# A change to a kernel

A Trainium2 kernel in Tile. Each change is traced through the code before it is run; then its result is given, and at the end why.

## The inputs

From the reference program:

~~~python
D_MODEL = 1024
BATCH = 1
SEQ = 512
DEPTH = 1
ATTN_HEAD_DIM = 64
ATTN_Q_HEADS = 16
ATTN_KV_HEADS = 2
ATTN_GROUP = ATTN_Q_HEADS // ATTN_KV_HEADS
ATTN_WIDTH = ATTN_Q_HEADS * ATTN_HEAD_DIM
ATTN_KV_WIDTH = ATTN_KV_HEADS * ATTN_HEAD_DIM
WINDOW = 128
ATTN_BLOCK = 128
HGRN_EXPAND = 128
HGRN_HEADS = D_MODEL // HGRN_EXPAND
HGRN_K = HGRN_EXPAND
HGRN_V = D_MODEL // HGRN_HEADS
HGRN_KEY_WIDTH = HGRN_HEADS * HGRN_K
HGRN_WIDTH = HGRN_HEADS * HGRN_V
CHUNK = 64
FFN_HIDDEN = -(-(8 * D_MODEL) // (3 * 256)) * 256
EPS = 1e-6
NEG_INF = -1e30
IN_SPLITS = (ATTN_WIDTH, ATTN_KV_WIDTH, ATTN_KV_WIDTH,
             HGRN_KEY_WIDTH, HGRN_KEY_WIDTH, HGRN_WIDTH, HGRN_WIDTH,
             D_MODEL, D_MODEL)
IN_WIDTH = sum(IN_SPLITS)
kernel_name = "hybrid_swa_sink_hgrn2_gated_block"
_drawn_inputs = setup_inputs
def setup_inputs(seed: int = 0) -> dict:
    key = jax.random.key(seed)
    ks = jax.random.split(key, 20)
    D, F = D_MODEL, FFN_HIDDEN
    nrm = lambda k, shape, fan_in: jax.random.normal(k, shape, jnp.float32) * fan_in ** -0.5
    gain = lambda k, shape: 1.0 + 0.05 * jax.random.normal(k, shape, jnp.float32)
    return {
        "x": jax.random.normal(ks[0], (BATCH, SEQ, D), jnp.float32),
        "norm_mix_g": gain(ks[1], (DEPTH, D)),
        "w_in": nrm(ks[2], (DEPTH, D, IN_WIDTH), D),
        "b_in": 0.01 * jax.random.normal(ks[3], (DEPTH, IN_WIDTH), jnp.float32),
        "attn_sinks": 0.5 * jax.random.normal(ks[4], (DEPTH, ATTN_Q_HEADS), jnp.float32),
        "hgrn_lb_logits": gain(ks[5], (DEPTH + 1, HGRN_KEY_WIDTH)),
        "hgrn_norm_g": gain(ks[6], (DEPTH, HGRN_WIDTH)),
        "w_branch_attn": nrm(ks[7], (DEPTH, ATTN_WIDTH, D), ATTN_WIDTH),
        "w_branch_hgrn": nrm(ks[8], (DEPTH, HGRN_WIDTH, D), HGRN_WIDTH),
        "w_out": nrm(ks[9], (DEPTH, D, D), D),
        "norm_ffn_g": gain(ks[10], (DEPTH, D)),
        "w_ffn_gate": nrm(ks[11], (DEPTH, D, F), D),
        "w_ffn_up": nrm(ks[12], (DEPTH, D, F), D),
        "w_ffn_down": nrm(ks[13], (DEPTH, F, D), F),
        "norm_final_g": gain(ks[14], (D,)),
    }
def setup_inputs(seed=0):
    import zlib
    import numpy as np
    out = dict(_drawn_inputs(seed))
    spreads = {}
    factors = {'b_in': 5.456, 'attn_sinks': 8.0, 'hgrn_lb_logits': 8.0, 'hgrn_norm_g': 3.5}
    for name, (base, spread) in spreads.items():
        noise = np.random.default_rng([zlib.crc32(name.encode()), seed]).standard_normal(out[name].shape)
        drawn = base * np.exp(spread * noise) if base else spread * noise
        out[name] = __import__('jax').numpy.asarray(drawn.astype(out[name].dtype))
    for name, factor in factors.items():
        out[name] = (out[name] * factor).astype(out[name].dtype)
    return out
~~~

## The kernel

This version passes the check below. Parts that the changes do not touch are left out, as marked.

~~~python
from contextlib import ExitStack, nullcontext
import concourse.bass as bass
import concourse.tile as tile
from concourse import mybir
from concourse._compat import with_exitstack
from concourse.masks import make_identity
F32 = mybir.dt.float32
F32R = mybir.dt.float32r
U32 = mybir.dt.uint32
AF = mybir.ActivationFunctionType
ALU = mybir.AluOpType
AX = mybir.AxisListType
P = 128
S = 512
NT = S // P
D = 1024
KD = D // P
HID = 2816
NF = HID // P
EPS = 1e-6
NEG = -1e30
C_K, C_V, C_HQ, C_HF, C_HI, C_HG, C_GA, C_GB = (
    1024, 1152, 1280, 2304, 3328, 4352, 5376, 6400)
NP = NF // 2
TAIL_P = 2
WARM = 28
AHEAD = 2
CST_PAD, TOP_PAD = 192, 480
class Weights:
    def __init__(self, nc, pool, units):
        self.nc, self.pool = nc, pool
        self.units = units
        self.raw = {}
        self.grans = []
        for u, (kind, *_rest) in enumerate(units):
            self.grans += [(u, kind, 0), (u, kind, 1)]
        self.ready = {}
        self.done = 0
        self.pos = 0
    def load(self, u):
        if u >= len(self.units) or u in self.raw:
            return
        kind, w, c0 = self.units[u]
        t = self.pool.tile([P, 2048], F32, tag="raw", bufs=2, name=f"raw{u}")
        if kind in ("r1", "r2"):
            self.nc.sync.dma_start(
                t.rearrange("p (f n) -> p f n", f=2),
                w[c0 * P:(c0 + 2) * P, :].rearrange("(f p) n -> p f n", p=P))
        elif kind == "n":
            k0, n0 = c0
            self.nc.sync.dma_start(
                t.rearrange("p (k n) -> p k n", k=4),
                w[k0 * P:(k0 + 4) * P, n0:n0 + 512].rearrange("(k p) n -> p k n", p=P))
        else:
            self.nc.sync.dma_start(
                t.rearrange("p (k n) -> p k n", k=KD),
                w[:, c0:c0 + 256].rearrange("(k p) n -> p k n", p=P))
        self.raw[u] = t
    def load_half(self, u, half):
        kind, w, c0 = self.units[u]
        if u not in self.raw:
            self.raw[u] = self.pool.tile([P, 2048], F32, tag="raw", bufs=2, name=f"raw{u}")
        self.nc.sync.dma_start(
            self.raw[u].rearrange("p (k n) -> p k n", k=KD)[:, :, half * P:half * P + P],
            w[:, c0 + half * P:c0 + half * P + P].rearrange("(k p) n -> p k n", p=P))
    def split(self, i, pool=None, bufs=3, high=None, low=None, low_after=None):
        u, kind, half = self.grans[i]
        self.load(u)
        if u:
            self.load(u + 1)
        nc, raw = self.nc, self.raw[u]
        if kind == "c":
            src = raw.rearrange("p (k n) -> p k n", k=KD)[:, :, half * P:(half + 1) * P]
            shape = dict(k=KD)
        else:
            n = 256 if kind == "k" else 512
            src = raw[:, half * 1024:(half + 1) * 1024].rearrange("p (k n) -> p k n", n=n)
            shape = dict(n=n)
        size = 1024
        if kind in ("r1", "r2"):
            self.sums(kind, half, raw)
            if kind == "r1" and not half:
                src, size = src[:, 0:1, :], 512
        pool = pool or self.pool
        h = pool.tile([P, 1024], F32R, tag="wh", bufs=bufs, name=f"wh{i}")
        l = pool.tile([P, 1024], F32R, tag="wl", bufs=bufs, name=f"wl{i}")
        hv = h[:, 0:size].rearrange("p (k n) -> p k n", **shape)
        lv = l[:, 0:size].rearrange("p (k n) -> p k n", **shape)
        if high is None:
            nc.scalar.activation(hv, src, AF.Copy)
        else:
            high.tensor_copy(hv, src)
        with low_after or nullcontext():
            (low or nc.vector).tensor_tensor(lv, src, hv.bitcast(F32), ALU.subtract)
        self.ready[i] = (hv, lv)
        self.done = i + 1
    def sums(self, kind, half, raw):
        b11, b12, b21, b22 = (raw[:, 512 * i:512 * i + 512] for i in range(4))
        add = lambda o, i0, i1: self.nc.vector.tensor_tensor(o, i0, i1, ALU.add)
        if kind == "r1":
            if not half:
                add(b11, b11, b12)
        elif not half:
            add(b12, b12, b22)
        else:
            add(b22, b11, b12)
            add(b21, b21, b22)
    def get(self, limit=None):
        i = self.pos
        self.pos += 1
        last = min(i + AHEAD, len(self.grans) - 1 if limit is None else limit)
        while self.done <= last:
            self.split(self.done)
        return self.ready.pop(i)
@with_exitstack
def block_kernel(ctx: ExitStack, tc: tile.TileContext, x, norm_mix_g, w_in, b_in,
                 attn_sinks, hgrn_lb_logits, hgrn_norm_g, w_branch_attn, w_branch_hgrn,
                 w_out, norm_ffn_g, w_ffn_gate, w_ffn_up, w_ffn_down, norm_final_g, out):
    nc = tc.nc
    dve, pool_e, pe = nc.vector, nc.gpsimd, nc.tensor
    tables = dict(last=None)
    def raw_ins(ins):
        return getattr(ins, "ins", ins)
    def act(out_, in_, func, **kw):
        if func not in (AF.Sigmoid, AF.Exp, AF.Ln):
            return nc.scalar.activation(out_, in_, func, **kw)
        if tables["last"] is None:
            ins = nc.scalar.activation(out_, in_, func, **kw)
        else:
            with tc.issue_after(tables["last"]):
                ins = nc.scalar.activation(out_, in_, func, **kw)
        tables["last"] = raw_ins(ins)
        return ins
    tt, stt = dve.tensor_tensor, dve.scalar_tensor_tensor
    x2, out2 = x[0], out[0]
    w_in, w_ba, w_bh, w_out = w_in[0], w_branch_attn[0], w_branch_hgrn[0], w_out[0]
    w_g, w_u, w_d = w_ffn_gate[0], w_ffn_up[0], w_ffn_down[0]
    def newpool(name, side, space=None):
        kw = dict(space=space) if space is not None else {}
        kw["reuse_waits"] = "tile"
        return tc.alloc_tile_pool(name=name, bufs=1, side=side, **kw)
    units = [("c", w_in, C_K), ("c", w_in, 0)]
    for p in range(1, 4):
        units += [("c", w_in, 256 * p), ("c", w_in, C_GA + 256 * (p - 1))]
    units += [("c", w_in, C_GA + 768)]
    for p in range(4):
        units += [("k", w_in, C_HI + 256 * p), ("c", w_in, C_HF + 256 * p),
                  ("c", w_in, C_HQ + 256 * p), ("c", w_in, C_HG + 256 * p)]
    for p in range(4):
        units += [("c", w_ba, 256 * p)]
    units += [("c", w_in, C_GB), ("c", w_in, C_GB + 256)]
    for p in range(4):
        units += [("c", w_bh, 256 * p)]
        if p < 2:
            units += [("c", w_in, C_GB + 512 + 256 * p)]
    units += [("n", w_out, (k0, n0)) for n0 in (0, 512) for k0 in (0, 4)]
    ffn = []
    for p in range(NP):
        ffn += [("g", p)] + ([("d", p - 1)] if 0 < p < NP - 1 else []) + [("u", p)]
    ffn += [("d", NP - 2), ("d", NP - 1)]
    for kind, p in ffn:
        units += [("r1", w_d, 2 * p) if kind == "d" else
                  ("c", w_g if kind == "g" else w_u, 256 * p)]
    units += [("r2", w_d, 2 * p) for p in range(NP)]
    cst = newpool("cst", "left")
    cst.tile([P, CST_PAD // 4], F32, name="pad")
    top = newpool("top", "right")
    top.tile([P, TOP_PAD // 4], F32, name="toppad")
    wpool = newpool("w", "left")
    upool = newpool("u", "left")
    W = Weights(nc, wpool, units)
    ident = cst.tile([P, P], F32, name="ident")
    make_identity(nc, ident)
    ones = cst.tile([P, P], F32, name="ones")
    dve.memset(ones, 1.0)
    neghalf = cst.tile([P, 16], F32, name="neghalf")
    dve.memset(neghalf, -0.5)
    low = cst.tile([P, P], F32, name="low")
    pool_e.affine_select(low, ones, pattern=[[-1, P]], compare_op=ALU.is_ge, fill=0.0,
                         base=0, channel_multiplier=1)
    up = cst.tile([P, P], F32, name="up")
    pool_e.affine_select(up, ones, pattern=[[1, P]], compare_op=ALU.is_ge, fill=0.0,
                         base=0, channel_multiplier=-1)
    low_m = low.bitcast(U32).unsqueeze(1).broadcast_to([P, NT, P])
    up_m = up.bitcast(U32).unsqueeze(1).broadcast_to([P, NT, P])
    uh = upool.tile([P, KD, S], F32R, name="uh")
    ul = upool.tile([P, KD, S], F32R, name="ul")
    hib = upool.tile([P, D], F32, name="hib")
    reset = upool.tile([P, S], F32, name="reset")
# ... lines 190 to 193 left out
    def ps1(shape, name):
        return psum.tile(shape, F32, tag="s1", bufs=3, name=name)
    def ps2(shape, name):
        return psum.tile(shape, F32, tag="s2", bufs=1, name=name)
    def psb(shape, name):
        return psum.tile(shape, F32, tag="big", bufs=3, name=name)
    xt = spool.tile([P, NT, D], F32, name="xt")
    rows = spool.tile([90, P], F32, name="rows")
    grow = spool.tile([8, P], F32, name="grow")
    def asrows(v):
        return v.rearrange("a (r c) -> (a r) c", c=P)
    def load_x(t):
        nc.sync.dma_start(xt[:, t, :], x2[t * P:(t + 1) * P, :])
    nc.scalar.dma_start(grow, asrows(norm_mix_g))
    load_x(0)
# ... lines 209 to 214 left out
    W.load_half(1, 1)
    nc.sync.dma_start(rows[0:58, :], asrows(b_in))
    nc.sync.dma_start(rows[58:66, :], asrows(norm_ffn_g))
    nc.sync.dma_start(rows[66:74, :], asrows(hgrn_norm_g))
    nc.sync.dma_start(rows[74:90, :], asrows(hgrn_lb_logits))
    sinks = cst.tile([P, 16], F32, name="sinks")
    nc.sync.dma_start(sinks, attn_sinks.broadcast_to([P, 16]))
    nc.sync.dma_start(hib, b_in[0:1, C_HI:C_HI + D].broadcast_to([P, D]))
    pg = psb([P, P], "pg")
    for _ in range(WARM):
        pe.transpose(pg, ident, ident)
    prm = cst.tile([P, 90], F32, name="prm")
    g_mix = cst.tile([P, 8], F32, name="g_mix")
    def rms_scale(dst, ssq, n, tmp):
        dve.tensor_scalar(tmp, ssq, 1.0 / n, EPS, ALU.mult, ALU.add)
        pool_e.tensor_tensor(dst, tmp, neghalf[:, 0:tmp.shape[-1]], ALU.pow)
    ssq = spool.tile([P, NT], F32, name="ssq")
    rstd = spool.tile([P, NT], F32, name="rstd")
    def normalize(t):
        junk = spool.tile([P, D], F32, tag="junk", bufs=2, name="junk")
        act(junk, xt[:, t, :], AF.Square, accum_out=ssq[:, t:t + 1])
        rms_scale(rstd[:, t:t + 1], ssq[:, t:t + 1], D, ssq[:, t:t + 1])
        return raw_ins(dve.tensor_scalar(xt[:, t, :], xt[:, t, :], rstd[:, t:t + 1], None,
                                         ALU.mult))
    def transposed(half):
        xs = [ps1([P, 2, 256], "xs") for _ in range(3)] + [ps2([P, 4, 256], "xs")]
        views = [xs[j % 4][:, j // 4, :] for j in range(KD)]
        for t2 in range(2):
            t = 2 * half + t2
            if half == 0:
                normalize(t)
            for j in range(KD):
                pe.transpose(views[j][:, t2 * P:t2 * P + P], xt[:, t, j * P:(j + 1) * P],
                             ident)
        return views, xs[3][:, 2, 0:90]
    def split_u(half, views):
        hs = slice(half * 256, half * 256 + 256)
        for j in range(KD):
            ins = act(uh[:, j, hs], views[j], AF.Copy, scale=g_mix[:, j:j + 1])
            ins2 = stt(ul[:, j, hs], views[j], g_mix[:, j:j + 1], uh.bitcast(F32)[:, j, hs],
                ALU.mult, ALU.subtract)
        return raw_ins(ins), raw_ins(ins2)
    def project_half(ps, w, half):
        (wh, wl), hs = w, slice(half * 256, half * 256 + 256)
        for k in range(KD):
            pe.matmul(ps[:, hs], wh[:, k, :], uh[:, k, hs], start=k == 0, stop=False)
            pe.matmul(ps[:, hs], wh[:, k, :], ul[:, k, hs], start=False, stop=False)
        for k in range(KD):
            pe.matmul(ps[:, hs], wl[:, k, :], uh[:, k, hs], start=False, stop=k == KD - 1)
    pe.transpose(pg[:, 0:8], grow, ident[0:8, 0:8])
    copied = raw_ins(act(g_mix, pg[:, 0:8], AF.Copy))
    views, _ = transposed(0)
    W.split(0)
    with tc.issue_after(copied):
        W.split(1, low=pool_e)
    after_h, after_l = split_u(0, views)
    with tc.issue_after(after_h):
        for t in (2, 3):
            scaled_x = normalize(t)
    views, pp = transposed(1)
    psk, psv0 = psb([P, S], "ps_k"), psb([P, S], "ps_v")
    w0, w1 = W.get(limit=1), W.get(limit=1)
    project_half(psk, w0, 0)
    project_half(psv0, w1, 0)
    split_u(1, views)
    pe.transpose(pp, rows, ident[0:90, 0:90])
    dve.tensor_copy(prm, pp)
    with tc.issue_after(after_l):
        W.split(2, high=dve, low_after=tc.issue_after(scaled_x))
    w2 = W.get(limit=2)
    psq0 = ps1([P, S], "ps_q0")
    project_half(psq0, w2, 0)
    project_half(psk, w0, 1)
    project_half(psv0, w1, 1)
    project_half(psq0, w2, 1)
    g_ffn, g_hn, lg0, lg1 = prm[:, 58:66], prm[:, 66:74], prm[:, 74:82], prm[:, 82:90]
    sink8 = cst.tile([P, 16], F32, name="sink8")
    dve.tensor_scalar(sink8, sinks, 8.0, None, ALU.mult)
    spool.release()
    gpool = newpool("gates", "left")
    ypool = newpool("y", "right")
    h0 = newpool("h0", "right")
    h1 = newpool("h1", "right")
    ap = newpool("attn", "right")
    m1 = gpool.tile([P, KD, S], F32, name="m1")
    yh = ypool.tile([P, KD, S], F32R, tag="h", name="yh")
    yl = ypool.tile([P, KD, S], F32R, tag="l", name="yl")
    lb = cst.tile([P, 8], F32, name="lb")
    omlb = cst.tile([P, 8], F32, name="omlb")
    nhfb = cst.tile([P, 8], F32, name="nhfb")
    def lower_bounds():
        lmx = h1.tile([P, 8], F32, name="lmx")
        le = h1.tile([P, 16], F32, name="le")
        lsum = h1.tile([P, 8], F32, name="lsum")
        tt(lmx, lg0, lg1, ALU.max)
        tt(le[:, 0:8], lg0, lmx, ALU.subtract)
        tt(le[:, 8:16], lg1, lmx, ALU.subtract)
        act(le, le, AF.Exp)
        tt(lsum, le[:, 0:8], le[:, 8:16], ALU.add)
        dve.reciprocal(lsum, lsum)
        tt(lb, le[:, 0:8], lsum, ALU.mult)
        dve.tensor_scalar(omlb, lb, -1.0, 1.0, ALU.mult, ALU.add)
        dve.tensor_scalar(nhfb, prm[:, C_HF // P:C_HF // P + 8], -1.0, None, ALU.mult)
    def bias(col):
        return prm[:, col // P:col // P + 1]
    def mm3(ps, wh, wl, ah, al):
        for k in range(KD):
            pe.matmul(ps, wh[:, k, :], ah[:, k, :], start=k == 0, stop=False)
            pe.matmul(ps, wh[:, k, :], al[:, k, :], start=False, stop=False)
            pe.matmul(ps, wl[:, k, :], ah[:, k, :], start=False, stop=k == KD - 1)
            if k in (2, 5):
                yield
    def mm3n(ps, ah, al, t, wh, wl, k0, first, last, nk=4):
        ts = slice(t * P, (t + 1) * P)
        for k in range(nk):
            pe.matmul(ps, ah[:, k0 + k, ts], wh[:, k, :], start=first and k == 0, stop=False)
            pe.matmul(ps, ah[:, k0 + k, ts], wl[:, k, :], start=False, stop=False)
            pe.matmul(ps, al[:, k0 + k, ts], wh[:, k, :], start=False,
                      stop=last and k == nk - 1)
    def project(evac, ah=uh, al=ul):
        wh, wl = W.get()
        ps = psb([P, S], "ps_big")
        yield from mm3(ps, wh, wl, ah, al)
        evac(ps)
        yield
    khh = [ap.tile([P, S], F32R, name=f"khh{g}") for g in range(2)]
    kll = [ap.tile([P, S], F32R, name=f"kll{g}") for g in range(2)]
    vhl = [ap.tile([P, NT, P], F32R, name=f"vhl{g}") for g in range(2)]
# ... lines 343 to 345 left out
        for half in range(2):
            hs = slice(half * 64, half * 64 + 64)
            act(khh[g][hs], psk[gs], AF.Identity, bias=bk[gs])
        for half in range(2):
            stt(kll[g][half * 64:half * 64 + 64], psk[gs], bk[gs], khh[g].bitcast(F32)[gs],
                ALU.add, ALU.subtract)
    vT = ap.tile([P, 2, S], F32, tag="yq", bufs=1, name="vT")[:, 0, :]
    act(vT, psv0, AF.Identity, bias=bias(C_V))
    def values():
        psv = ps1([P, NT, P], "psv")
        for n in range(NT):
            pe.transpose(psv[:, n, :], vT[:, n * P:(n + 1) * P], ident)
        for g in range(2):
            gs = slice(g * 64, g * 64 + 64)
            act(vhl[g][:, :, 0:64], psv[:, :, gs], AF.Copy)
            tt(vhl[g][:, :, 64:128], psv[:, :, gs], vhl[g].bitcast(F32)[:, :, 0:64],
               ALU.subtract)
    qsts = {}
    def evac_q(c):
        def go(ps):
            bq = bias(c)
            for par in range(2):
                q = ap.tile([P, S], F32R, tag="q", bufs=8, name="qst")
                rs = slice(par * 64, par * 64 + 64)
                ot = slice(64 - par * 64, 128 - par * 64)
                act(q[rs], ps[rs], AF.Identity, bias=bq[rs])
                stt(q[ot], ps[rs], bq[rs], q.bitcast(F32)[rs], ALU.add, ALU.subtract)
                qsts[c // 64 + par] = q
        return go
    def evac_ga(j):
        def go(ps):
            act(m1[:, j, :], ps, AF.Identity, bias=bias(C_GA + P * j))
        return go
    yqs, sts, terms_of = {}, {}, {}
    def scores(i, n):
# ... lines 381 to 391 left out
        st = ap.tile([P, 4, 129], F32, tag="S", bufs=2, name="st")
# ... lines 393 to 398 left out
        mx = ap.tile([P, 4], F32, tag="mx", bufs=2, name="mx")
        dve.tensor_reduce(mx, st, AX.X, ALU.max)
        dve.tensor_scalar(mx, mx, -0.125, None, ALU.mult)
        sm = ap.tile([P, 4], F32, tag="sm", bufs=2, name="sm")
# ... lines 403 to 409 left out
    def probs(i, n):
# ... lines 411 to 414 left out
        ph = ap.tile([P, 4, P], F32R, tag="ph", bufs=2, name="ph")
        pl = ap.tile([P, 4, P], F32R, tag="pl", bufs=2, name="pl")
# ... lines 417 to 420 left out
        else:
            cur, prev = [], []
            for nm, src in (("h", ph), ("l", pl)):
                c = ap.tile([P, 4, P], F32R, tag="c" + nm, bufs=1, name="c" + nm)
# ... lines 425 to 427 left out
                v = ap.tile([P, 4, P], F32R, tag="v" + nm, bufs=1, name="v" + nm)
# ... lines 429 to 435 left out
    def outputs(i, n):
        g = i // 2
        ns = slice(n * P, (n + 1) * P)
        if n == 0:
            yqs[i] = ap.tile([P, 2, S], F32, tag="yq", bufs=1, name="yq")
# ... lines 441 to 445 left out
        lo = ap.tile([64, 4, P], F32, tag="lo", bufs=1, name="lo")
# ... lines 447 to 455 left out
    def open_hgrn():
        ap.release()
        pools["o"] = newpool("o", "left")
        pools["h"] = newpool("h2", "right")
        pools["of"] = pools["o"].tile([P, KD, S], F32, name="of")
        pools["aT"] = [pools["h"].tile([P, NT, P], F32, name=f"aT{i}") for i in range(2)]
        for a in pools["aT"]:
            pool_e.memset(a, 0.0)
    def v8(z):
        return z.rearrange("p (n c) -> p n c", c=64)
    def v42(z):
        return z.rearrange("p (s two c) -> p s two c", two=2, c=64)
    hd_state = [dict() for _ in range(8)]
    vals = {}
    def T(tag, shape=(P, S), bufs=1, pool=None):
        return (pool or pools["h"]).tile(list(shape), F32, tag=tag, bufs=bufs, name=tag)
    def evac_f(hd):
        def go(ps):
            z = hd_state[hd]
            z["sn"], z["lf"] = T("sn", bufs=2, pool=h0), T("lf", bufs=4, pool=h1)
            act(z["lf"], ps, AF.Sigmoid, bias=bias(C_HF + P * hd))
            act(z["sn"], ps, AF.Sigmoid, bias=nhfb[:, hd:hd + 1], scale=-1.0)
            dve.tensor_scalar(z["lf"], z["lf"], omlb[:, hd:hd + 1], lb[:, hd:hd + 1],
                              ALU.mult, ALU.add)
        return go
    def evac_hq(hd):
        def go(ps):
            q = hd_state[hd]["q"] = T("q", bufs=2, pool=h0)
            bq = bias(C_HQ + P * hd)
            act(q, ps, AF.Sigmoid, bias=bq)
            stt(q, ps, bq, q, ALU.add, ALU.mult)
        return go
    def evac_hg(hd):
        def go(ps):
            sg = hd_state[hd]["sg"] = T("sg", bufs=4)
            act(sg, ps, AF.Sigmoid, bias=bias(C_HG + P * hd))
            act(m1[:, hd, :], m1[:, hd, :], AF.Sigmoid)
        return go
# ... lines 494 to 506 left out
    def hgrn_log(hd):
        z = hd_state[hd]
        act(z["lf"], z["lf"], AF.Ln)
    def hgrn_prep(hd):
# ... lines 511 to 524 left out
        EB = b
# ... lines 526 to 535 left out
        KS, QS = e, EB
# ... lines 537 to 544 left out
    def hgrn_intra(hd):
# ... lines 546 to 555 left out
        A = pools["aT"][hd % 2]
# ... lines 557 to 562 left out
    def hgrn_keys(hd):
        z = hd_state[hd]
        pk = ps1([P, 3, P], "pk")
        for s in range(3):
            pe.transpose(pk[:, s, :], z["KS"][:, s * P:(s + 1) * P], ident)
        kT = z["kT"] = T("kT", (P, 3, P))
        act(kT, pk, AF.Copy)
    def hgrn_states(hd):
        z = hd_state[hd]
        vs = z["v"] = vals[hd // 2][:, :, (hd % 2) * P:(hd % 2) * P + P]
        pu = ps1([P, 3, P], "pu")
        for s in range(3):
            pe.matmul(pu[:, s, :], z["kT"][:, s, :], vs[:, s, :], start=True, stop=True)
        st = z["st"] = T("st", (P, 3, P))
        dve.tensor_copy(st[:, 0, :], pu[:, 0, :])
        for s in (1, 2):
            stt(st[:, s, :], st[:, s - 1, :], z["dec2"][:, s:s + 1], pu[:, s, :],
                ALU.mult, ALU.add)
    def hgrn_outputs(hd):
        z = hd_state[hd]
        A = pools["aT"][hd % 2]
# ... lines 584 to 595 left out
    def hgrn_gate(hd):
        z = hd_state[hd]
        pt = ps1([P, NT, P], "pot")
        for s in range(NT):
            pe.transpose(pt[:, s, :], z["sq"][:, s, :], ident)
        stt(pools["of"][:, hd, :], pt.rearrange("p s c -> p (s c)"), g_hn[:, hd:hd + 1],
            z["sg"], ALU.mult, ALU.mult)
    def evac_ya(j):
        def go(ps):
            tt(m1[:, j, :], ps, m1[:, j, :], ALU.mult)
        return go
    def stream():
# ... lines 608 to 617 left out
        for p in range(4):
            yield from values_hgrn(p)
            for ev in (evac_f, evac_hq, evac_hg):
                for a in range(2):
                    yield from project(ev(2 * p + a))
        for j in range(KD):
            yield from project(evac_ya(j), yh, yl)
    beside = {}
    def at(slot, f, *args):
        beside.setdefault(slot, []).append((f, args))
    at(0, values)
    at(3, lower_bounds)
# ... lines 630 to 645 left out
    slot = 0
    for _ in stream():
        for f, args in beside.pop(slot, ()):
            f(*args)
        slot += 1
    for s in sorted(beside):
        for f, args in beside[s]:
            f(*args)
    pools["h"].release()
    h1.release()
    h0.release()
    mp = newpool("m", "right")
    ohlp = newpool("ohl", "right")
    oh = ohlp.tile([P, KD, S], F32R, name="oh")
    ol = ohlp.tile([P, KD, S], F32R, name="ol")
    for j in range(KD):
        act(oh[:, j, :], pools["of"][:, j, :], AF.Copy)
        tt(ol[:, j, :], pools["of"][:, j, :], oh.bitcast(F32)[:, j, :], ALU.subtract)
    def run(gen):
        for _ in gen:
            pass
    mh = ypool.tile([P, KD, S], F32R, tag="h", name="mh")
    ml = ypool.tile([P, KD, S], F32R, tag="l", name="ml")
    sgs = {}
    def evac_gb(j):
        def go(ps):
            sgs[j] = mp.tile([P, S], F32, tag="sg", bufs=4, name="sgm")
            act(sgs[j], ps, AF.Sigmoid, bias=bias(C_GB + P * j))
        return go
    def evac_yb(j):
        def go(ps):
            t = mp.tile([P, S], F32, tag="mt", bufs=2, name="mt")
            tt(t, ps, sgs[j], ALU.mult)
            tt(t, t, m1[:, j, :], ALU.add)
            act(mh[:, j, :], t, AF.Copy)
            tt(ml[:, j, :], t, mh.bitcast(F32)[:, j, :], ALU.subtract)
        return go
    for j in range(4):
        run(project(evac_gb(j)))
    for j in range(KD):
        run(project(evac_yb(j), oh, ol))
        if j % 2 and j < 4:
            for a in range(2):
                run(project(evac_gb(j + 3 + a)))
# ... lines 690 to 693 left out
    upool.release()
    hpool = newpool("hn", "left")
    u2pool = newpool("u2", "left")
    rp = newpool("r", "right")
    hn = hpool.tile([P, NT, D], F32, name="hn")
    for t in range(NT):
        nc.sync.dma_start(hn[:, t, :], x2[t * P:(t + 1) * P, :])
    u2h = u2pool.tile([P, KD, S], F32R, name="u2h")
    R = u2pool.tile([P, S], F32, name="R")
    u2l = u2pool.tile([P, KD, S], F32R, name="u2l")
    sq2 = rp.tile([P, NT, 2], F32, name="sq2")
    for c in range(2):
        cs = slice(512 * c, 512 * c + 512)
        if c:
            last2 = ps2([P, 2, S], "ps_o2")
            pss = [ps1([P, S], "ps_o"), ps1([P, S], "ps_o"), last2[:, 0, :], last2[:, 1, :]]
        else:
            pss = [psb([P, S], "ps_o") for _ in range(3)] + [ps1([P, S], "ps_o")]
        for g in range(2):
            wh, wl = W.get()
            for t in range(NT):
                mm3n(pss[t], mh, ml, t, wh, wl, 2 * g, g == 0, False, 2)
        w2, w3 = W.get(), W.get()
        for t in range(NT):
            mm3n(pss[t], mh, ml, t, *w2, 4, False, False, 2)
            mm3n(pss[t], mh, ml, t, *w3, 6, False, True, 2)
        if c:
            px = [ps1([P, S], "px") for _ in range(3)] + [psb([P, S], "px")]
        else:
            px = [psb([P, S], "px") for _ in range(3)] + [ps1([P, S], "px")]
        for t in range(NT):
            tt(hn[:, t, cs], pss[t], hn[:, t, cs], ALU.add)
            for jj in range(4):
                j = 4 * c + jj
                pe.transpose(px[jj][:, t * P:(t + 1) * P], hn[:, t, j * P:(j + 1) * P], ident)
            jk = rp.tile([P, S], F32, tag="jk", bufs=2, name="jk")
            act(jk, hn[:, t, cs], AF.Square, accum_out=sq2[:, t, c:c + 1])
        for jj in range(4):
            j = 4 * c + jj
            act(u2h[:, j, :], px[jj], AF.Copy, scale=g_ffn[:, j:j + 1])
            stt(u2l[:, j, :], px[jj], g_ffn[:, j:j + 1], u2h.bitcast(F32)[:, j, :],
                ALU.mult, ALU.subtract)
    sq = rp.tile([P, NT], F32, name="sq2s")
    dve.tensor_reduce(sq, sq2, AX.X, ALU.add)
    rstd2 = u2pool.tile([P, NT], F32, name="rstd2")
    rms_scale(rstd2, sq, D, sq)
# ... lines 740 to 743 left out
    def psg(name):
        return psum.tile([P, S], F32, tag="g", bufs=2, name=name)
    zpool = newpool("z", "right")
    fp = newpool("f", "right")
    zh = zpool.tile([P, NP, 4, 256], F32R, name="zh")
    zl = zpool.tile([P, NP, 4, 256], F32R, name="zl")
    bc = psg("ps_bc")
    rounds1 = {n: [psum.tile([P, S], F32, name=f"{n}_{i}") for i in range(2)]
               for n in ("n1y1", "a12b21", "n4b22")}
    stream_end = len(W.grans) - 1 - 2 * TAIL_P
    def row_scale():
        diag = fp.tile([P, NT, P], F32, tag="zg", bufs=2, name="diag")
        for t in range(NT):
            dve.tensor_scalar(diag[:, t, :], ident, rstd2[:, t:t + 1], None, ALU.mult)
        pe.matmul(bc, ones, diag.rearrange("p t c -> p (t c)"), start=True, stop=True)
        dve.tensor_copy(R, bc)
    def fproject(then=None):
        wh, wl = W.get(limit=stream_end)
        ps = psg("ps_f")
        run(mm3(ps, wh, wl, u2h, u2l))
        if then:
            then()
        return ps
    forms1, gates_of, z8s = {}, {}, {}
    def gate(p):
        gates_of[p] = []
        for a in range(2):
            zg = fp.tile([P, S], F32, tag="zg", bufs=2, name="zg")
            tt(zg, fproject(row_scale if p == 0 and a == 0 else None), R, ALU.mult)
            sg = fp.tile([P, S], F32, tag="sg", bufs=1, name="sgf")
            act(sg, zg, AF.Sigmoid)
            pool_e.tensor_tensor(zg, zg, sg, ALU.mult)
            pool_e.tensor_tensor(zg, zg, R, ALU.mult)
            gates_of[p].append(zg)
    def halves(v):
        return v.rearrange("p (a c) -> p a c", a=2)
    def up_(p):
        z8 = fp.tile([P, 8, 256], F32, tag="z8", bufs=1, name="z8")
        n1, n4, a12, a11, s2, s3, a22, a21 = (z8[:, i, :] for i in range(8))
        for a in range(2):
            dst = z8.rearrange("p (a b) c -> p a b c", a=2)[:, :, 3 - a, :]
            tt(dst, halves(fproject()), halves(gates_of[p][a]), ALU.mult)
            if not a:
                tt(s3, a21, a11, ALU.subtract)
        tt(n1, a21, a22, ALU.subtract)
        tt(s2, a11, n1, ALU.subtract)
        tt(n4, a12, s2, ALU.subtract)
        h1 = fp.tile([P, 3, 256], F32R, tag="h1", bufs=2, name="f1h")
        l1 = fp.tile([P, 3, 256], F32R, tag="l1", bufs=2, name="f1l")
        for h, l, src in ((h1, l1, z8[:, 0:3, :]), (zh[:, p], zl[:, p], z8[:, 3:7, :])):
            act(h, src, AF.Copy)
            tt(l, src, h.bitcast(F32), ALU.subtract)
        forms1[p] = h1, l1
    def product(ps, ah, al, wh, wl, first, last):
        for i in range(2):
            ts = slice(i * P, (i + 1) * P)
            for n, (x, w) in enumerate(((ah, wh), (ah, wl), (al, wh))):
                pe.matmul(ps[i], x[:, ts], w, start=first and n == 0, stop=last and n == 2)
    def round1(p):
        h, l = forms1.pop(p)
        for names in (("n1y1",), ("a12b21", "n4b22")):
            wh, wl = W.get(limit=stream_end)
            for b, n in enumerate(names):
                f = dict(n1y1=0, n4b22=1, a12b21=2)[n]
                product(rounds1[n], h[:, f], l[:, f], wh[:, b], wl[:, b],
                        p == 0, p == NP - 1)
    for kind, p in ffn:
        dict(g=gate, u=up_, d=round1)[kind](p)
    fp.release()
    u2pool.release()
    wd = newpool("wd", "left")
    dp = newpool("d", "right")
    gfin = dp.tile([P, D], F32, name="gfin")
    nc.sync.dma_start(gfin, norm_final_g.unsqueeze(0).broadcast_to([P, D]))
    sides = (slice(0, S), slice(S, D))
    for n, places in (("n1y1", ((0, 1), (2, 1))), ("a12b21", ((0, 0),)),
                      ("n4b22", ((0, 1),))):
        for i in range(2):
            ev = dp.tile([P, S], F32, tag="ev", bufs=6, name="ev")
            act(ev, rounds1[n][i], AF.Copy)
            for t, side in places:
                dst = hn[:, t + i, sides[side]]
                pool_e.tensor_tensor(dst, dst, ev, ALU.add)
    psum.release()
    psum = newpool("psd", "left", bass.MemoryType.PSUM)
    acc = {n: [psum.tile([P, S], F32, name=f"{n}_{i}") for i in range(2)]
           for n in ("a11b11", "s3y3", "s2y2", "a22y4")}
    form = dict(a11b11=0, s2y2=1, s3y3=2, a22y4=3)
    for p in range(NP - TAIL_P):
        for names in (("a11b11", "s3y3"), ("a22y4", "s2y2")):
            wh, wl = W.get(limit=stream_end)
            for b, n in sorted(enumerate(names), key=lambda v: v[1] == "a22y4"):
                product(acc[n], zh[:, p, form[n]], zl[:, p, form[n]], wh[:, b], wl[:, b],
                        p == 0, False)
    for g in range(2 * TAIL_P):
        W.split(stream_end + 1 + g, wd, 2 * TAIL_P)
    def tail(n, i):
        for p in range(NP - TAIL_P, NP):
            g = stream_end + 1 + 2 * (p - NP + TAIL_P) + (n in ("s2y2", "a22y4"))
            wh, wl = W.ready[g]
            b = int(n in ("s3y3", "s2y2"))
            ts = slice(i * P, (i + 1) * P)
            ah, al = zh[:, p, form[n], ts], zl[:, p, form[n], ts]
            for m, (x, w) in enumerate(((ah, wh), (ah, wl), (al, wh))):
                pe.matmul(acc[n][i], x, w[:, b], start=False, stop=p == NP - 1 and m == 2)
        return acc[n][i]
    jks = {}
    def start_row(t):
        s2 = dp.tile([P, 5], F32, tag="s2", bufs=4, name="s2d")
        dve.memset(s2[:, 4:5], EPS)
        jks[t] = s2
    def square(t, c):
        jk = dp.tile([P, 256], F32, tag="jk", bufs=2, name="jkd")
        act(jk, hn[:, t, 256 * c:256 * c + 256], AF.Square, scale=1.0 / 32.0,
            accum_out=jks[t][:, c:c + 1])
    def add_side(t, side, src):
        for c in (2 * side, 2 * side + 1):
            cs = slice(c * 256, c * 256 + 256)
            o = (c % 2) * 256
            tt(hn[:, t, cs], src[:, o:o + 256], hn[:, t, cs], ALU.add)
            square(t, c)
    def finish_row(t, late):
        y = hn[:, t, :]
        early, l0 = sides[1 - late], late * S
        ls, rest = slice(l0, l0 + 256), slice(l0 + 256, l0 + S)
        for hs in (early, ls):
            pool_e.tensor_tensor(y[:, hs], y[:, hs], gfin[:, hs], ALU.mult)
        s1 = dp.tile([P, 1], F32, tag="s1", bufs=4, name="s1d")
        dve.tensor_reduce(s1, jks[t], AX.X, ALU.add)
        r1 = dp.tile([P, 1], F32, tag="r1", bufs=4, name="r1d")
        pool_e.tensor_tensor(r1, s1, neghalf[:, 0:1], ALU.pow)
        act(y[:, early], y[:, early], AF.Copy, scale=r1)
        dve.tensor_scalar(y[:, ls], y[:, ls], r1, None, ALU.mult)
        stt(y[:, rest], y[:, rest], r1, gfin[:, rest], ALU.mult, ALU.mult)
        for q, hs in ((nc.scalar, early), (nc.sync, sides[late])):
            q.dma_start(out2[t * P:(t + 1) * P, hs], y[:, hs])
    vs = []
    for i in range(2):
        p1 = tail("a11b11", i)
        start_row(i)
        v = dp.tile([P, S], F32, tag="v", bufs=2, name="v")
        act(v, p1, AF.Copy)
        add_side(i, 0, p1)
        vs.append(v)
    for i in range(2):
        tt(vs[i], tail("s2y2", i), vs[i], ALU.subtract)
        add_side(i, 1, vs[i])
        finish_row(i, 1)
    for i in range(2):
        t = 2 + i
        tt(vs[i], tail("s3y3", i), vs[i], ALU.add)
        start_row(t)
        add_side(t, 1, vs[i])
        tt(hn[:, t, 0:S], hn[:, t, 0:S], vs[i], ALU.subtract)
    for i in range(2):
        add_side(2 + i, 0, tail("a22y4", i))
        finish_row(2 + i, 0)
    for pl in (dp, zpool, top):
        pl.release()
    for pl in (wd, hpool, wpool, cst):
        pl.release()
    psum.release()
_INS = ["x", "norm_mix_g", "w_in", "b_in", "attn_sinks", "hgrn_lb_logits", "hgrn_norm_g",
        "w_branch_attn", "w_branch_hgrn", "w_out", "norm_ffn_g", "w_ffn_gate", "w_ffn_up",
        "w_ffn_down", "norm_final_g"]
_OUTS = [((1, 512, 1024), "float32")]
def kernel(**inputs):
# ... lines 911 to 914 left out
    from concourse.bass_utils import run_bass_kernel_spmd as _run
    nc = _bacc.Bacc("TRN2", target_bir_lowering=False, num_devices=1)
    arrays, args = {}, []
    for name in _INS:
        a = _np.ascontiguousarray(inputs[name])
        arrays[f"in_{name}_dram"] = a
        args.append(nc.dram_tensor(f"in_{name}_dram", a.shape, _mybir.dt.from_np(a.dtype),
                                   kind="ExternalInput").ap())
    for i, (shape, dtype) in enumerate(_OUTS):
        dt = _mybir.dt.from_np(_np.dtype(dtype))
        args.append(nc.dram_tensor(f"out_{i}_dram", shape, dt, kind="ExternalOutput").ap())
    with _tile.TileContext(nc, schedule_with_timeline_sim=True) as tc:
        block_kernel(tc, *args)
    r = _run(nc, [arrays], core_ids=[0])
    return r.results[0]["out_0_dram"]
~~~

## The check

Each version is built for the chip and then run in the instruction-level simulator with its race detector on. The run must end, and the outputs must be finite and agree with the reference within bounds. A version can fail by a data race, a semaphore race, a deadlock, NaN or inf, wrong values, a read of memory that it has not written, or a refusal by the build. The simulator fills memory that was never written with NaN and refuses most reads of bytes that still belong to an earlier tile. Tile gives a tile its slot at its first write; tiles of one tag take their slots in the order in which the code first writes them, while other ready work may be reordered; a deadlock over slots is found when the kernel is built. The race detector takes semaphore waits and drains, with what follows from them, as order. Queue order serves between TensorE's matmuls and transposes, except in the row-tile case below; on another engine it does not order a compute instruction's write after an earlier compute instruction's read, whatever the distance. It also counts as data races, when nothing orders them, two engines on one PSUM bank and 32-partition quadrant, reads included; two matmuls from different row tiles of one tiling mode into one bank and quadrant; and two Pool instructions in which different Q7 cores both read or both write the same 16 partitions, the cores being counted from each operand's start partition. A wait on an engine's compute instruction covers its earlier compute instructions. Most reads of SBUF or PSUM bytes last written under another tensor's name are refused, padding included.

## Change 1, to the kernel above

~~~diff
--- before.py
+++ after.py
@@ -22,7 +22,7 @@
 C_K, C_V, C_HQ, C_HF, C_HI, C_HG, C_GA, C_GB = (
     1024, 1152, 1280, 2304, 3328, 4352, 5376, 6400)
 NP = NF // 2
-TAIL_P = 2
+TAIL_P = 3
 WARM = 28
 AHEAD = 2
 CST_PAD, TOP_PAD = 192, 480
@@ -42,10 +42,13 @@
             return
         kind, w, c0 = self.units[u]
         t = self.pool.tile([P, 2048], F32, tag="raw", bufs=2, name=f"raw{u}")
-        if kind in ("r1", "r2"):
+        if kind == "r1":
             self.nc.sync.dma_start(
                 t.rearrange("p (f n) -> p f n", f=2),
                 w[c0 * P:(c0 + 2) * P, :].rearrange("(f p) n -> p f n", p=P))
+        elif kind == "r2":
+            for i, r in enumerate(c0):
+                self.nc.sync.dma_start(t[:, D * i:D * i + D], w[r * P:r * P + P, :])
         elif kind == "n":
             k0, n0 = c0
             self.nc.sync.dma_start(
@@ -78,9 +81,9 @@
             shape = dict(n=n)
         size = 1024
         if kind in ("r1", "r2"):
-            self.sums(kind, half, raw)
+            self.sums(u, half, raw)
             if kind == "r1" and not half:
-                src, size = src[:, 0:1, :], 512
+                src, size = src[:, 1:2, :], 512
         pool = pool or self.pool
         h = pool.tile([P, 1024], F32R, tag="wh", bufs=bufs, name=f"wh{i}")
         l = pool.tile([P, 1024], F32R, tag="wl", bufs=bufs, name=f"wl{i}")
@@ -94,17 +97,18 @@
             (low or nc.vector).tensor_tensor(lv, src, hv.bitcast(F32), ALU.subtract)
         self.ready[i] = (hv, lv)
         self.done = i + 1
-    def sums(self, kind, half, raw):
-        b11, b12, b21, b22 = (raw[:, 512 * i:512 * i + 512] for i in range(4))
+    def sums(self, u, half, raw):
+        kind, _, rows = self.units[u]
+        x = [raw[:, 512 * i:512 * i + 512] for i in range(4)]
         add = lambda o, i0, i1: self.nc.vector.tensor_tensor(o, i0, i1, ALU.add)
-        if kind == "r1":
-            if not half:
-                add(b11, b11, b12)
+        if kind == "r2":
+            if rows[half] % 2 == 0:
+                add(x[2 * half + 1], x[2 * half], x[2 * half + 1])
         elif not half:
-            add(b12, b12, b22)
+            add(x[1], x[1], x[3])
         else:
-            add(b22, b11, b12)
-            add(b21, b21, b22)
+            add(x[3], x[0], x[1])
+            add(x[2], x[2], x[3])
     def get(self, limit=None):
         i = self.pos
         self.pos += 1
@@ -156,12 +160,14 @@
     units += [("n", w_out, (k0, n0)) for n0 in (0, 512) for k0 in (0, 4)]
     ffn = []
     for p in range(NP):
-        ffn += [("g", p)] + ([("d", p - 1)] if 0 < p < NP - 1 else []) + [("u", p)]
-    ffn += [("d", NP - 2), ("d", NP - 1)]
+        ffn += [("g", p)] + ([("d", p - 1)] if p else []) + [("u", p)]
+    ffn += [("d", NP - 1)]
     for kind, p in ffn:
         units += [("r1", w_d, 2 * p) if kind == "d" else
                   ("c", w_g if kind == "g" else w_u, 256 * p)]
-    units += [("r2", w_d, 2 * p) for p in range(NP)]
+    rows2 = list(range(NF - 2 * TAIL_P))
+    rows2 += list(range(NF - 2 * TAIL_P, NF, 2)) + list(range(NF - 2 * TAIL_P + 1, NF, 2))
+    units += [("r2", w_d, tuple(rows2[i:i + 2])) for i in range(0, NF, 2)]
     cst = newpool("cst", "left")
     cst.tile([P, CST_PAD // 4], F32, name="pad")
     top = newpool("top", "right")
@@ -747,9 +753,9 @@
     fp = newpool("f", "right")
     zh = zpool.tile([P, NP, 4, 256], F32R, name="zh")
     zl = zpool.tile([P, NP, 4, 256], F32R, name="zl")
-    bc = psg("ps_bc")
     rounds1 = {n: [psum.tile([P, S], F32, name=f"{n}_{i}") for i in range(2)]
-               for n in ("n1y1", "a12b21", "n4b22")}
+               for n in ("s3y3", "a22y4", "s2y2")}
+    bc = rounds1["s2y2"][1]
     stream_end = len(W.grans) - 1 - 2 * TAIL_P
     def row_scale():
         diag = fp.tile([P, NT, P], F32, tag="zg", bufs=2, name="diag")
@@ -779,21 +785,32 @@
         return v.rearrange("p (a c) -> p a c", a=2)
     def up_(p):
         z8 = fp.tile([P, 8, 256], F32, tag="z8", bufs=1, name="z8")
-        n1, n4, a12, a11, s2, s3, a22, a21 = (z8[:, i, :] for i in range(8))
-        for a in range(2):
-            dst = z8.rearrange("p (a b) c -> p a b c", a=2)[:, :, 3 - a, :]
-            tt(dst, halves(fproject()), halves(gates_of[p][a]), ALU.mult)
-            if not a:
-                tt(s3, a21, a11, ALU.subtract)
-        tt(n1, a21, a22, ALU.subtract)
-        tt(s2, a11, n1, ALU.subtract)
-        tt(n4, a12, s2, ALU.subtract)
-        h1 = fp.tile([P, 3, 256], F32R, tag="h1", bufs=2, name="f1h")
-        l1 = fp.tile([P, 3, 256], F32R, tag="l1", bufs=2, name="f1l")
-        for h, l, src in ((h1, l1, z8[:, 0:3, :]), (zh[:, p], zl[:, p], z8[:, 3:7, :])):
+        a12, n1, n4, a11, a22, s2, s3, a21 = (z8[:, i, :] for i in range(8))
+        h1 = fp.tile([P, 3, 256], F32R, tag="h1", bufs=1, name="f1h")
+        l1 = fp.tile([P, 3, 256], F32R, tag="l1", bufs=1, name="f1l")
+        forms1[p] = h1, l1
+        def split(h, l, src):
             act(h, src, AF.Copy)
             tt(l, src, h.bitcast(F32), ALU.subtract)
-        forms1[p] = h1, l1
+        def place(a):
+            dst = z8.rearrange("p (a b) c -> p a b c", a=2)[:, :, 0 if a else 3, :]
+            tt(dst, halves(fproject()), halves(gates_of[p][a]), ALU.mult)
+        place(0)
+        tt(s3, a21, a11, ALU.subtract)
+        if p < NP - 1:
+            place(1)
+            tt(n1, a21, a22, ALU.subtract)
+            tt(s2, a11, n1, ALU.subtract)
+            split(h1, l1, z8[:, 4:7, :])
+        else:
+            split(h1[:, 2], l1[:, 2], s3)
+            place(1)
+            split(h1[:, 0], l1[:, 0], a22)
+            tt(n1, a21, a22, ALU.subtract)
+            tt(s2, a11, n1, ALU.subtract)
+            split(h1[:, 1], l1[:, 1], s2)
+        tt(n4, a12, s2, ALU.subtract)
+        split(zh[:, p], zl[:, p], z8[:, 0:4, :])
     def product(ps, ah, al, wh, wl, first, last):
         for i in range(2):
             ts = slice(i * P, (i + 1) * P)
@@ -801,10 +818,10 @@
                 pe.matmul(ps[i], x[:, ts], w, start=first and n == 0, stop=last and n == 2)
     def round1(p):
         h, l = forms1.pop(p)
-        for names in (("n1y1",), ("a12b21", "n4b22")):
+        for names in (("s3y3",), ("a22y4", "s2y2")):
             wh, wl = W.get(limit=stream_end)
             for b, n in enumerate(names):
-                f = dict(n1y1=0, n4b22=1, a12b21=2)[n]
+                f = dict(a22y4=0, s2y2=1, s3y3=2)[n]
                 product(rounds1[n], h[:, f], l[:, f], wh[:, b], wl[:, b],
                         p == 0, p == NP - 1)
     for kind, p in ffn:
@@ -816,36 +833,48 @@
     gfin = dp.tile([P, D], F32, name="gfin")
     nc.sync.dma_start(gfin, norm_final_g.unsqueeze(0).broadcast_to([P, D]))
     sides = (slice(0, S), slice(S, D))
-    for n, places in (("n1y1", ((0, 1), (2, 1))), ("a12b21", ((0, 0),)),
-                      ("n4b22", ((0, 1),))):
-        for i in range(2):
-            ev = dp.tile([P, S], F32, tag="ev", bufs=6, name="ev")
-            act(ev, rounds1[n][i], AF.Copy)
-            for t, side in places:
-                dst = hn[:, t + i, sides[side]]
-                pool_e.tensor_tensor(dst, dst, ev, ALU.add)
+    def onto(t, side, src, op=ALU.add):
+        dst = hn[:, t, sides[side]]
+        tt(dst, dst, src, op)
+    evs = []
+    for i in range(2):
+        ev = dp.tile([P, S], F32, tag="ev", bufs=2, name="ev")
+        act(ev, rounds1["s3y3"][i], AF.Copy)
+        evs.append(ev)
+    for i in range(2):
+        onto(2 + i, 0, rounds1["a22y4"][i])
+    for i in range(2):
+        onto(i, 1, rounds1["s2y2"][i])
+        tt(evs[i], rounds1["s2y2"][i], evs[i], ALU.add)
+    for i in range(2):
+        onto(2 + i, 1, evs[i])
+        onto(2 + i, 0, evs[i], ALU.subtract)
     psum.release()
     psum = newpool("psd", "left", bass.MemoryType.PSUM)
     acc = {n: [psum.tile([P, S], F32, name=f"{n}_{i}") for i in range(2)]
-           for n in ("a11b11", "s3y3", "s2y2", "a22y4")}
-    form = dict(a11b11=0, s2y2=1, s3y3=2, a22y4=3)
+           for n in ("a11b11", "n1y1", "a12b21", "n4b22")}
+    form = dict(a12b21=0, n1y1=1, n4b22=2, a11b11=3)
     for p in range(NP - TAIL_P):
-        for names in (("a11b11", "s3y3"), ("a22y4", "s2y2")):
+        for names in (("a11b11", "n1y1"), ("a12b21", "n4b22")):
             wh, wl = W.get(limit=stream_end)
-            for b, n in sorted(enumerate(names), key=lambda v: v[1] == "a22y4"):
+            for b, n in enumerate(names):
                 product(acc[n], zh[:, p, form[n]], zl[:, p, form[n]], wh[:, b], wl[:, b],
                         p == 0, False)
     for g in range(2 * TAIL_P):
         W.split(stream_end + 1 + g, wd, 2 * TAIL_P)
+    order = dict(last=None)
     def tail(n, i):
-        for p in range(NP - TAIL_P, NP):
-            g = stream_end + 1 + 2 * (p - NP + TAIL_P) + (n in ("s2y2", "a22y4"))
-            wh, wl = W.ready[g]
-            b = int(n in ("s3y3", "s2y2"))
-            ts = slice(i * P, (i + 1) * P)
-            ah, al = zh[:, p, form[n], ts], zl[:, p, form[n], ts]
-            for m, (x, w) in enumerate(((ah, wh), (ah, wl), (al, wh))):
-                pe.matmul(acc[n][i], x, w[:, b], start=False, stop=p == NP - 1 and m == 2)
+        with tc.issue_after(order["last"]) if order["last"] else nullcontext():
+            for p in range(NP - TAIL_P, NP):
+                g = stream_end + 1 + p - NP + TAIL_P + TAIL_P * (n in ("a12b21", "n4b22"))
+                wh, wl = W.ready[g]
+                b = int(n in ("n1y1", "n4b22"))
+                ts = slice(i * P, (i + 1) * P)
+                ah, al = zh[:, p, form[n], ts], zl[:, p, form[n], ts]
+                for m, (x, w) in enumerate(((ah, wh), (ah, wl), (al, wh))):
+                    ins = pe.matmul(acc[n][i], x, w[:, b], start=False,
+                                    stop=p == NP - 1 and m == 2)
+        order["last"] = raw_ins(ins)
         return acc[n][i]
     jks = {}
     def start_row(t):
@@ -877,27 +906,28 @@
         stt(y[:, rest], y[:, rest], r1, gfin[:, rest], ALU.mult, ALU.mult)
         for q, hs in ((nc.scalar, early), (nc.sync, sides[late])):
             q.dma_start(out2[t * P:(t + 1) * P, hs], y[:, hs])
-    vs = []
     for i in range(2):
         p1 = tail("a11b11", i)
         start_row(i)
-        v = dp.tile([P, S], F32, tag="v", bufs=2, name="v")
+        start_row(2 + i)
+        v = dp.tile([P, S], F32, tag="ev", bufs=2, name="v")
         act(v, p1, AF.Copy)
-        add_side(i, 0, p1)
-        vs.append(v)
+        onto(2 + i, 1, p1, ALU.subtract)
+        onto(i, 1, p1, ALU.subtract)
+        onto(i, 0, p1)
+        y = hn[:, 2 + i, 0:S]
+        pool_e.tensor_tensor(y, y, v, ALU.add)
+        for c in range(2):
+            square(2 + i, c)
     for i in range(2):
-        tt(vs[i], tail("s2y2", i), vs[i], ALU.subtract)
-        add_side(i, 1, vs[i])
+        w1 = tail("n1y1", i)
+        add_side(2 + i, 1, w1)
+        onto(i, 1, w1)
+        finish_row(2 + i, 1)
+    for i in range(2):
+        add_side(i, 0, tail("a12b21", i))
+        add_side(i, 1, tail("n4b22", i))
         finish_row(i, 1)
-    for i in range(2):
-        t = 2 + i
-        tt(vs[i], tail("s3y3", i), vs[i], ALU.add)
-        start_row(t)
-        add_side(t, 1, vs[i])
-        tt(hn[:, t, 0:S], hn[:, t, 0:S], vs[i], ALU.subtract)
-    for i in range(2):
-        add_side(2 + i, 0, tail("a22y4", i))
-        finish_row(2 + i, 0)
     for pl in (dp, zpool, top):
         pl.release()
     for pl in (wd, hpool, wpool, cst):
~~~

### Trace

1. The hunks in order.
- `TAIL_P` goes from 2 to 3: the tail row count, the `wd` slots and `stream_end` follow.
- `load`: an "r2" unit now carries a tuple of two row indices and is filled by two DMAs.
- `split`/`sums`: "r1" takes the sums that "r2" had; "r2" adds only for even rows.
- `units`: the "d" entries move, and the "r2" rows are reordered.
- `rounds1`: new keys; `bc` becomes `rounds1["s2y2"][1]` in place of a "g" tile.
- `up_`: new layout of `z8`; `h1`/`l1` go to bufs=1.
- `round1`: other names and form indices.
- Evacuation: `ev` bufs 6 to 2; DVE reads PSUM directly.
- Second pass and `tail`: other products, a new `g`, an `issue_after` chain.
- Final rows: new order of additions; `v` uses tag "ev"; `start_row(2 + i)` moves forward.

2. Weights, "r1". `x` is b11, b12, b21, b22, each 512 wide. Half 0: `add(x[1], x[1], x[3])` gives y3 = b12+b22, and `src[:, 1:2, :]` of the first 1024 columns is that block, 512 wide as `size` says. Half 1: x[3] = b11+y3 = y2, then x[2] = b21+y2 = y4. The split source is [y4, y2], which `("a22y4", "s2y2")` reads at b=0 and 1. Half 1 overwrites x[3] after half 0 read it, on the same raw tile, so Tile tracks the hazard.

3. Weights, "r2". NF = 22 and 22-6 = 16, so `rows2` is 0..15, 16, 18, 20, 17, 19, 21. The units are (0,1), ..., (14,15), (16,18), (20,17), (19,21). An even row r yields [b11, b11+b12], an odd one [b21, b22]. In unit (20,17), half 0 adds into x[1] and half 1 adds nothing. Each DMA writes `t[:, D*i:D*i+D]`, [128,1024], and together they fill all 2048 columns. Is `c0` used as a number anywhere for "r2"? `split` uses only `kind` and `half`, and `load_half` is for "c" units. No.

4. Indices into the stream. There are 22 "r2" grans, and `stream_end` leaves the last 6. The loop `range(8)` does 16 gets, rows 0..15: even for `("a11b11", "n1y1")`, odd for `("a12b21", "n4b22")`. In `tail`, p=8 gives `stream_end+1+0`, row 16, or +3, row 17; p=10 gives +2, row 20, or +5, row 21. These agree with the order of step 3. Each gran is split once, since `done` equals `stream_end+1` when the explicit splits begin.

5. `up_`. The `dst` for a=0 takes places 3 and 7, which are a11 and a21; for a=1 places 0 and 4, a12 and a22. Then s3 = a21-a11, n1 = a21-a22, s2 = a11-n1, n4 = a12-s2. `z8[:, 4:7]` is a22, s2, s3, matching `dict(a22y4=0, s2y2=1, s3y3=2)`. `z8[:, 0:4]` is a12, n1, n4, a11, matching `form`. For p=10 the three parts are split one by one into indices 2, 0, 1, each after its source exists, and `split(zh...)` follows n4. Every part of `h1` is written before `round1(10)`.

6. Can one slot of `h1`/`l1` deadlock? The list is now g0, u0, g1, d0, u1, ..., g10, d9, u10, d10. `forms1[p-1]` is popped and used in d(p-1), ahead of u(p), which writes the next tile. All users of the old tile precede the new first write in code, and d(p-1) needs nothing from u(p). Weights follow the same `ffn` list, so each `get` receives its own gran. No cycle arises.

7. `bc`. PSUM holds 6 tiles of `rounds1` and 2 "g" slots: 8 banks. `row_scale` writes s2y2_1 with start and stop, and `dve.tensor_copy(R, bc)` reads it, under one tile name. The first product there comes in `round1(0)` with `first` true. The Trainium skill says the first matmul of a group clears the written-bits over its bank and overwrites, so the old scale is not added. The copy-before-matmul order is a tracked hazard within one tile.

8. Algebra. Wanted: C11 = a11b11+a12b21; C12 = s2y2-a11b11+n1y1+n4b22; C22 = s2y2+s3y3-a11b11+n1y1; C21 = a22y4-s2y2-s3y3+a11b11. Expanding C12: s2y2+n1y1 = a11(b11+b12+b22)-(a21-a22)b22; adding n4b22 and removing a11b11 leaves a11b12+a12b22. C21: `onto(2+i,0,a22y4)`, then minus `evs` = s2y2+s3y3, then plus `v` = a11b11 on Pool. C22: plus `evs`, minus p1, plus w1. C12: plus s2y2, minus p1, plus w1, plus n4b22. C11: plus p1, plus a12b21. All signs agree, as `onto` computes dst minus src.

9. Row statistics. `start_row(i)` and `start_row(2+i)` take four "s2" tiles, bufs=4. For rows 2+i, columns 0 and 1 come from `square` after C21 is complete, and 2 and 3 from `add_side(2+i,1,w1)` when C22 is complete. For rows i, 0 and 1 come from a12b21, 2 and 3 from n4b22, each the last term. Column 4 is the memset. All five are written before `tensor_reduce`. All four rows reach `finish_row`.

10. Operands. `tt(evs[i], rounds1["s2y2"][i], evs[i], ADD)` and the `onto` calls have one PSUM input each, as the skill's limit for VectorE requires. The new Pool add takes `y` and `v`, both SBUF. `act(v, p1)` and DVE reads touch one bank; Tile serializes two engines on one bank of a tile. Pool operands all start at partition 0, so cores match.

11. Slots of "ev": order ev0, ev1, v0, v1. The evs' last readers, the `onto` calls on sides 1 and 0, precede the tail in code and do not depend on it. The `psd` banks await the PSUM readers of the `rounds1` and "g" tiles, which also precede the tail in code. No cycle.

12. `issue_after` in `tail` ties each matmul to the last one of the previous tail, in code order: a11b11 0,1; n1y1 0,1; a12b21 0, n4b22 0; then those with 1. The matmuls need splits traced earlier, and the third tail unit's raw slot needs only the first tail unit's splits. The `wd` tags hold 6 slots for 6 grans. Acyclic.

13. Space in the tail, bytes per partition: cst 2944, w 40960, hn 16384, wd 6×8192 = 49152, top 480, z 90112, dp 4096+4096+2048+384 = 10624. The sum is 210656, against about 208 KiB. In the FFN phase before the change: 2944+40960+16384+34848+480+90112+26624 = 212352, which did build, with the same lower pools beneath. So the tail sum lies under a peak already accepted. The new FFN phase shrinks by 6144.

14. `wd` now reaches byte 109440, past the former end of `u2` (95136), into addresses that `fp` held from about 101,800 up. Are old readers there waited for? Both pools are released first, and slot reuse waits are Tile's, made from tile releases; `fp`'s tiles have all their accessors traced before. `wh`/`wl` in `wd` are written over all 1024 columns before any matmul reads them, so no stale bytes are read.

15. Forecast. Lines left out, such as 740 to 743, presumably swap pools. No fault was found in algebra, indices, slots or banks. The riskiest new access is the `wd` tile over former `fp` bytes, closed by `fp.release()` before `wd = newpool(...)` and full writes by `split`. Next comes the PSUM alias `bc`, closed by `p == 0` as start. The version is expected to pass.

Verdict before the run: it passes the check (chance of passing: 84 in 100).

### Result

The version passed the check. It also gave the right result on a Trainium2 chip.

## Why change 1 passed

A near version deadlocked:

~~~text
DeadlockException: Deadlock detected!
Tile raw84_7033 (needed by I-7034, InstDMACopy from kernel.py::46) is waiting for a slot of tag 'raw' of pool 'w' (bufs=2); all of that tag's slots are held by raw82_6967, raw83_7026.
If the tiles on a line above must be live at the same time, raise bufs= for their tag or give some of them another tag.
  line 953, in kernel: with _tile.TileContext(nc, schedule_with_timeline_sim=True) as tc:
~~~

From that version to this one (the hunks that bear on the fault; 2 others are left out):

~~~diff
--- before.py
+++ after.py
@@ -43,8 +43,11 @@
         kind, w, c0 = self.units[u]
         t = self.pool.tile([P, 2048], F32, tag="raw", bufs=2, name=f"raw{u}")
-        if kind in ("r1", "r2"):
+        if kind == "r1":
             self.nc.sync.dma_start(
                 t.rearrange("p (f n) -> p f n", f=2),
                 w[c0 * P:(c0 + 2) * P, :].rearrange("(f p) n -> p f n", p=P))
+        elif kind == "r2":
+            for i, r in enumerate(c0):
+                self.nc.sync.dma_start(t[:, D * i:D * i + D], w[r * P:r * P + P, :])
         elif kind == "n":
             k0, n0 = c0
@@ -162,7 +166,7 @@
         units += [("r1", w_d, 2 * p) if kind == "d" else
                   ("c", w_g if kind == "g" else w_u, 256 * p)]
-    units += [("r2", w_d, 2 * p) for p in range(NP)]
-    tail_order = [(u, half) for half in range(2)
-                  for u in range(len(units) - TAIL_P, len(units))]
+    rows2 = list(range(NF - 2 * TAIL_P))
+    rows2 += list(range(NF - 2 * TAIL_P, NF, 2)) + list(range(NF - 2 * TAIL_P + 1, NF, 2))
+    units += [("r2", w_d, tuple(rows2[i:i + 2])) for i in range(0, NF, 2)]
     cst = newpool("cst", "left")
     cst.tile([P, CST_PAD // 4], F32, name="pad")
@@ -172,5 +176,4 @@
     upool = newpool("u", "left")
     W = Weights(nc, wpool, units)
-    W.grans[-2 * TAIL_P:] = [(u, "r2", half) for u, half in tail_order]
     ident = cst.tile([P, P], F32, name="ident")
     make_identity(nc, ident)
~~~

The easiest place to break is the loading of the three tail units through tag "raw", `bufs=2`. The tail wants even rows split first: `stream_end + 1 + p - NP + TAIL_P + TAIL_P * (...)` expects grans in row order 16, 18, 20, 17, 19, 21.

Here the rows themselves are packed in that order, by `rows2 += list(range(NF - 2 * TAIL_P, NF, 2)) + ...`. The units are (16,18), (20,17), (19,21), and `self.grans += [(u, kind, 0), (u, kind, 1)]` keeps both halves of a unit adjacent. Unit 82 is finished after two splits, so the third unit, 84, can have its slot.

The near version kept units of neighbouring rows and permuted the grans: `W.grans[-2 * TAIL_P:]` gave (82,0), (83,0), (84,0), (82,1), (83,1), (84,1). Splitting (83,0) calls `self.load(u + 1)`, the load of raw84, while raw82 and raw83 each still have half 1 to be read. The message names exactly these: raw84 waits, the slots "are held by raw82_6967, raw83_7026".

Likely the half-1 splits could not overtake, because their "wh"/"wl" tiles are first written after those of (84,0), which needs raw84. The two-slot limit comes from the code and the message. That build made no program.

The trace in hindsight. Step 12 decided it: "the third tail unit's raw slot needs only the first tail unit's splits", supported by the row order 16, 18, 20, 17, 19, 21 in steps 3 and 4. One detail of step 10 is false, without effect: the `onto` calls that take `evs[i]` have no PSUM input, not one. 

The recount gives 210656 bytes in the tail, 212352 in the FFN phase before the change, about 101,800 for the lower end of `fp`, and six "wh" slots for six grans.

Step 15 named another access, `wd` over former `fp` bytes, as the riskiest; the pass settles that one and the `bc` alias for the simulator, and the right result on the chip agrees. Step 15 guessed at left-out lines with "presumably swap pools", and step 14 rested slot waits on Tile. Step 12 did not spell out that adjacent halves are what frees the slot.

To carry over. When a change reorders the pieces taken from buffered loads, count how many loaded tiles still have an unread piece when the next load is issued, and compare that with the tag's `bufs`. The count must stay below `bufs` where, as in the near version, the unread pieces go into tiles of tags that the new load's pieces take first. Here, permuting rows inside the loads left one such tile, raw83, when raw84 was due, while permuting the halves left two, so that no slot was free.
